# A change to a kernel

A Trainium2 kernel in Tile. Each change is traced through the code before it is run; then its result is given, and at the end why.

## The inputs

From the reference program:

~~~python
D_MODEL = 1024
BATCH = 1
SEQ = 1024
DEPTH = 1
DEC_BATCH = 8
DEC_SEQ = 4
PAST_LEN = 1024
PAGE_SIZE = 128
N_ATT_HEADS = 8
ATT_HEAD_DIM = 64
D_ATT = N_ATT_HEADS * ATT_HEAD_DIM
DILATED_CFGS = ((128, 1), (512, 4), (2048, 16))
WIN_MAX = 2048
SSM_CH = 16
D_SSM = D_MODEL - D_ATT
N_SSM_GROUPS = D_SSM // SSM_CH
SSM_STATE = 64
D_IN = 3 * D_ATT + D_SSM
N_MEM = 256
MEM_HEADS = 4
MEM_HEAD_DIM = D_MODEL // MEM_HEADS
D_FF = -(-8 * D_MODEL // (3 * 256)) * 256
DEEPNORM_ALPHA = (2 * DEPTH) ** 0.25
DEEPNORM_BETA = (8 * DEPTH) ** -0.25
EPS = 1e-5
NEG = -1e30
kernel_name = "hymba_s5_longnet_memxattn_deepnorm_step"
_first_inputs = setup_inputs
_narrow_inputs = setup_inputs
~~~

The reference program's inputs, by name, type and shape:

~~~text
x_prompt: float32 [1, 1024, 1024]
x_sample: float32 [8, 4, 1024]
cache_win_k: float32 [1, 8, 1024, 8, 64]
cache_win_v: float32 [1, 8, 1024, 8, 64]
state_ssm_re: float32 [1, 8, 32, 64]
state_ssm_im: float32 [1, 8, 32, 64]
cache_mem_k: float32 [1, 8, 256, 4, 256]
cache_mem_v: float32 [1, 8, 256, 4, 256]
mem_prompt: float32 [1, 256, 1024]
w_in: float32 [1, 1024, 2048]
g_att: float32 [1, 512]
g_ssm: float32 [1, 512]
ssm_a_re: float32 [1, 32, 64]
ssm_a_im: float32 [1, 32, 64]
ssm_log_dt: float32 [1, 32]
ssm_b_re: float32 [1, 32, 64, 16]
ssm_b_im: float32 [1, 32, 64, 16]
ssm_c_re: float32 [1, 32, 16, 64]
ssm_c_im: float32 [1, 32, 16, 64]
ssm_d: float32 [1, 32, 16]
w_glu: float32 [1, 512, 512]
b_glu: float32 [1, 512]
w_out: float32 [1, 1024, 1024]
ln1_g: float32 [1, 1024]
ln1_b: float32 [1, 1024]
w_mem_q: float32 [1, 1024, 1024]
w_mem_k: float32 [1, 1024, 1024]
w_mem_v: float32 [1, 1024, 1024]
w_mem_o: float32 [1, 1024, 1024]
ln2_g: float32 [1, 1024]
ln2_b: float32 [1, 1024]
w_gate: float32 [1, 1024, 2816]
w_up: float32 [1, 1024, 2816]
w_down: float32 [1, 2816, 1024]
ln3_g: float32 [1, 1024]
ln3_b: float32 [1, 1024]
~~~

## The kernel

This version passes the check below. Parts that the changes do not touch are left out, as marked.

~~~python
import math
from contextlib import ExitStack
import numpy as np
import concourse.bass as bass
import concourse.tile as tile
from concourse import mybir
F32 = mybir.dt.float32
F32R = mybir.dt.float32r
BF16 = mybir.dt.bfloat16
AF = mybir.ActivationFunctionType
OP = mybir.AluOpType
PSUM = bass.MemoryType.PSUM
NP_, NS, T = 1024, 32, 1056
BLK = ((0, 384), (384, 384), (768, 288))
ALPHA = 2.0 ** 0.25
EPS = 1e-5
NEG = -1e30
KSEL = np.array([i for i in range(512) if i % 16 < 4] + list(range(512, 1024)))
NF = 22
DOWN = [(0, 4), (4, 4), (8, 4), (12, 2), (14, 8)]
NC = 2
MO, GU = 50, 58
DN = GU + 2 * NF
def _strips(w):
    k, n = w.shape
    return w.reshape(k // 128, 128, n // 128, 128).transpose(2, 1, 0, 3).reshape(n // 128, 128, k)
def _mov(w):
    k, n = w.shape
    return w.reshape(k // 512, 4, 128, n // 256, 256).transpose(3, 0, 2, 1, 4).reshape(-1, 128, 1024)
def _pairs(w):
    k, n = w.shape
    j = 1024 // k
    return w.reshape(k // 128, 128, n // (128 * j), j, 128).transpose(2, 1, 3, 0, 4).reshape(-1, 128, 1024)
def _weight_stream(i):
    w_in = i["w_in"][0]
    out = [_strips(w_in[:, 1536:2048]), _strips(w_in[:, 0:512]), _strips(w_in[:, 512:1024]),
           _mov(w_in[:, 1024:1536]), _pairs(i["w_glu"][0]), _pairs(i["w_out"][0][512:]),
           _pairs(i["w_out"][0][:512]),
           _strips(i["w_mem_k"][0]), _mov(i["w_mem_v"][0]), _strips(i["w_mem_q"][0]), _strips(i["w_mem_o"][0])]
    g, u, d = _strips(i["w_gate"][0]), _strips(i["w_up"][0]), i["w_down"][0]
    for f in range(NF):
        out += [g[f:f + 1], u[f:f + 1]]
    for f0, nf in DOWN:
        out.append(_pairs(d[f0 * 128:(f0 + nf) * 128]))
    return np.concatenate(out, 0)
def _weights_rel(d):
    w = (d >= 0) & (d <= 128)
    w = w.astype(np.float64) + ((d >= 0) & (d <= 512) & (d % 4 == 0)) + ((d >= 0) & (d <= 2048) & (d % 16 == 0))
    return np.where(w > 0, np.log(np.maximum(w, 1)), NEG).astype(np.float32)
# ... lines 50 to 68 left out
def _pk(v):
    return v.reshape(-1, 128).T
# ... lines 71 to 97 left out
_OUTS = {"yT": (128, 8448), "kT": (512, T), "v": (T, 512), "memkT": (128, 2048), "memv": (128, 2048),
# ... lines 99 to 112 left out
class Body:
    def __init__(self, tc, a, dbg=None, upto=99):
        self.tc, self.nc, self.a = tc, tc.nc, a
        self.dbg, self.upto = dbg or {}, upto
    def dump(self, name, ap):
        if name in self.dbg:
            self.nc.sync.dma_start(self.a["dbg_" + name], ap)
    def const(self, val):
        if val not in self._c:
            t = self.cp.tile([128, 1], F32, name=f"c{len(self._c)}", tag=f"c{len(self._c)}")
            self.nc.vector.memset(t[:], val)
            self._c[val] = t
        return self._c[val]
    def ps(self, w=512):
        self._n += 1
        return self.pp.tile([128, w], F32, name=f"g{self._n}", tag="g", bufs=4)
    def ps2(self, w=512):
        self._n += 1
        return self.pp2.tile([128, w], F32, name=f"s{self._n}", tag="s", bufs=self.nps2)
    def psq(self):
        self._n += 1
        return self.pp2.tile([128, 512], F32, name=f"q{self._n}", tag="q", bufs=2)
    def t(self, pool, shape, tag, dt=F32, bufs=1):
        self._n += 1
        return pool.tile(shape, dt, name=f"{tag}_{self._n}", tag=tag, bufs=bufs)
    def fetch(self):
        i = self.w_f
        if i >= self.limit or i >= len(self.rows):
            return
        r = self.t(self.wp, [128, 1024], "wraw", bufs=2)
        self.nc.scalar.dma_start(r[:], self.a["wst"][self.rows[i]])
        self.w_raw[i] = r
        self.w_f += 1
    def split(self, dst=None):
        i = self.w_s
        if i not in self.w_raw:
            return
        r = self.w_raw.pop(i)
        h, l = dst or (self.t(self.wp, [128, 1024], n, F32R, 4) for n in ("whi", "wlo"))
        self.nc.scalar.copy(h[:], r[:])
        self.nc.vector.tensor_tensor(out=l[:], in0=r[:], in1=h[:], op=OP.subtract)
        self.w[i] = (h, l)
        self.w_s += 1
        self.fetch()
    def prefetch(self, limit, splits):
        self.limit = limit
        self.fetch()
        self.fetch()
        for _ in range(splits):
            self.split()
    def release(self, i):
        del self.w[i]
        self.split()
    def mm3(self, out, wh, wl, xh, xl, start, stop):
        mm = self.nc.tensor.matmul
        mm(out, wh, xh, start=start, stop=False)
        mm(out, wh, xl, start=False, stop=False)
        mm(out, wl, xh, start=False, stop=stop)
    def gemm(self, base, nstrips, x, evac, kt=8, blocks=(0, 1, 2), group=4, rel=2):
        nper = 8 // kt
        for g0 in range(0, nstrips, group):
            gs = range(g0, min(g0 + group, nstrips))
            for b in blocks:
                nb = BLK[b][1]
                for s in gs:
                    wh, wl = self.w[base + s]
                    for j in range(nper):
                        ps = self.ps()
                        for k in range(kt):
                            c = (j * kt + k) * 128
                            xh, xl = x(b, k)
                            self.mm3(ps[:, :nb], wh[:, c:c + 128], wl[:, c:c + 128], xh, xl, k == 0, k == kt - 1)
                        evac(s * nper + j, b, ps)
                    if b == rel:
                        self.release(base + s)
                    yield
    def unit(self, tag):
        return [[self.t(self.ap_, [128, 4, BLK[b][1]], f"{tag}{p}{b}", F32R) for p in "hl"] for b in range(3)]
    def run(self):
        with ExitStack() as st:
            self.body(st)
    def body(self, st):
# ... lines 195 to 200 left out
        pool = lambda name, **kw: tc.tile_pool(name=name, bufs=1, **kw)
# ... lines 202 to 213 left out
    def phase12(self, st):
        tc, nc, a = self.tc, self.nc, self.a
        A = [self.unit("a0"), self.unit("a1")]
        xa = lambda b, k: (A[k // 4][b][0][:, k % 4, :], A[k // 4][b][1][:, k % 4, :])
        scr = lambda name, shape: self.dp.tile(shape, F32, name=name, tag=name)
# ... lines 219 to 225 left out
        self.s_mv = scr("s_mv", [128, 2048])
# ... lines 227 to 233 left out
        with tc.tile_pool(name="ostage", bufs=1) as og:
            self.project(A, xa, og)
        self.rest()
    def project(self, A, xa, og):
        tc, nc, a = self.tc, self.nc, self.a
        def evac_q(n, b, ps):
            off, w = BLK[b]
            w = min(w, 1024 - off)
            r = self.t(og, [128, 384], "stg", bufs=3)
            nc.scalar.activation(r[:, :w].rearrange("p (t r i) -> p t r i", r=4, i=32),
                                 ps[:, :w].rearrange("p (t i r) -> p t r i", r=4, i=32), AF.Copy, scale=0.125)
            if b == 2:
                nc.scalar.activation(self.qs[:, n, :], ps[:, 256:288], AF.Copy, scale=0.125)
            nc.sync.dma_start(self.s_q[n * 128:(n + 1) * 128, off:off + w], r[:, :w])
        def evac_k(n, b, ps):
            off, w = BLK[b]
            r = self.t(og, [128, 384], "stg", bufs=3)
            nc.scalar.copy(r[:, :w], ps[:, :w])
            if b == 2:
                nc.scalar.copy(self.ks[:, n, :], ps[:, 256:288])
            for o in (self.s_k, a["kT"]):
                nc.sync.dma_start(o[n * 128:(n + 1) * 128, off:off + w], r[:, :w])
        def evac_v(r, ch, ps):
            t_ = self.t(og, [128, 384], "stg", bufs=3)
            lo, row = (0, 128 * r) if r < 8 else (96, 1024)
            nc.scalar.copy(t_[lo:, :256], ps[lo:, :256])
            for o in (a["v"], self.s_v):
                nc.sync.dma_start(o[row:row + 128 - lo, 256 * ch:256 * ch + 256], t_[lo:, :256])
        def lhs_x(r, k):
            b, c = (r // 3, 128 * (r % 3)) if r < 8 else (2, 160)
            return tuple(t_[:, k % 4, c:c + 128] for t_ in A[k // 4][b])
        self.nps2 = 2
        with tc.tile_pool(name="ps_a", bufs=1, space=PSUM) as self.pp2, tc.tile_pool(name="ssm_small", bufs=1) as self.sp, tc.tile_pool(name="ssm_part", bufs=1) as sh, \
                tc.tile_pool(name="sample", bufs=1) as sap:
# ... lines 268 to 294 left out
            def evac_u(n, b, ps):
# ... lines 296 to 303 left out
                               ps[:, :w].rearrange("p (c s) -> p c s", s=8))
                if b == 2:
                    for d in (u[:, 0:4, 0:8], u[:, 4:8, 136:144]):
                        nc.scalar.copy(d.rearrange("p t b -> p b t"), ps[:, 256:288].rearrange("p (b t) -> p b t", t=4))
                    nc.sync.dma_start(self.s_u[n * 128:(n + 1) * 128, :], u[:].rearrange("p s c -> p (s c)"))
            self.gemm_n(0, 4, xa, evac_u, group=2)
            self.ssm()
            self.gemm_n(4, 4, xa, evac_q)
            finish = self.sample_attn(sap)
            self.gemm_n(8, 4, xa, evac_k)
            self.gemm_v(12, 2, lhs_x, [8], evac_v, False)
            finish()
        self.nps2 = 4
        self.pp2 = self.st.enter_context(tc.tile_pool(name="ps_b", bufs=1, space=PSUM))
        with tc.tile_pool(name="sq", bufs=1) as self.sqp:
            self.sq = [[self.t(self.sqp, [128, 384], f"sq{h}{b}") for b in range(3)] for h in range(2)]
            self.nc.gpsimd.tensor_copy(out=self.sq[0][2][:, 256:288], in_=self.qsum[:])
            with tc.tile_pool(name="attn_a", bufs=1) as apa, tc.tile_pool(name="attn_p", bufs=1) as self.app:
                self.attn_setup(apa)
                self.gemm_v(12, 2, lhs_x, range(8), evac_v)
                self.load_v(0)
                att = self.attention()
                for _ in self.glu():
                    for _ in range(3):
                        next(att)
                while next(att) < 20:
                    pass
                self.mix0 = self.unit("a0")
                self.split_first()
                for i, _ in enumerate(self.out_ssm()):
                    for _ in range(3):
                        next(att, None)
                for _ in att:
                    pass
            self.out_proj()
    def gemm_v(self, base, nch, lhs, rows, evac, release=True):
        mm = self.nc.tensor.matmul
        for ch in range(nch):
            ws = [self.w[base + 2 * ch + i] for i in range(2)]
            for r in rows:
                ps = self.ps()
                for k in range(8):
                    c = (k % 4) * 256
                    wh, wl = (w[:, c:c + 256] for w in ws[k // 4])
                    xh, xl = lhs(r, k)
                    mm(ps[:, :256], xh, wh, start=k == 0, stop=False)
                    mm(ps[:, :256], xh, wl, start=False, stop=False)
                    mm(ps[:, :256], xl, wh, start=False, stop=k == 7)
                    if release and r == rows[-1] and k % 4 == 3:
                        self.release(base + 2 * ch + k // 4)
                evac(r, ch, ps)
    def load_mem(self, pool, tags, stage):
        nc = self.nc
        m = [[self.t(pool, [128, 4, 256], tags[2 * h + x], F32R) for x in range(2)] for h in range(2)]
        for q in range(4):
            r = self.t(stage, [128, 2, 256], "stg", bufs=3)
            nc.sync.dma_start(r[:, :, :256], self.a["memT"][:, q * 512:(q + 1) * 512].rearrange("p (k n) -> p k n", n=256))
            h, l = (t_[:, 2 * (q % 2):2 * (q % 2) + 2] for t_ in m[q // 2])
            nc.scalar.copy(h, r[:, :, :256])
            nc.vector.tensor_tensor(out=l, in0=r[:, :, :256], in1=h, op=OP.subtract)
        return m
    def evac_mem(self, o1, o2, c, ps, stage):
        r = self.t(stage, [128, 512], "stg", bufs=3)
        self.nc.scalar.copy(r[:, :256], ps[:, :256])
        for o in (o1, o2):
            self.nc.sync.dma_start(o[:, c:c + 256], r[:, :256])
    def gemm_mem(self, pool):
        m = self.load_mem(pool, ("mm0", "mm1", "mm2", "mm3"), pool)
        for s in range(8):
            wh, wl = self.w[26 + s]
            ps = self.ps()
            for k in range(8):
                h, l = (t_[:, k % 4, :] for t_ in m[k // 4])
                self.mm3(ps[:, :256], wh[:, k * 128:k * 128 + 128], wl[:, k * 128:k * 128 + 128], h, l, k == 0, k == 7)
            self.evac_mem(self.a["memkT"], self.s_mk, s * 256, ps, pool)
            self.release(26 + s)
        self.gemm_v(34, 4, lambda r, k: tuple(t_[:, k % 4, 128 * r:128 * r + 128] for t_ in m[k // 4]), range(2),
                    lambda r, ch, ps: self.evac_mem(self.a["memv"], self.s_mv, 1024 * r + 256 * ch, ps, pool))
    def rstd(self, ps, n, y, q, eps=EPS):
        nc = self.nc
        nc.scalar.activation(y[:, :n], ps[:, :n], AF.Abs_reciprocal_sqrt, bias=self.const(eps)[:])
        nc.vector.tensor_tensor(out=q[:, :n], in0=y[:, :n], in1=y[:, :n], op=OP.mult)
        nc.vector.scalar_tensor_tensor(out=q[:, :n], in0=ps[:, :n], scalar=eps, in1=q[:, :n], op0=OP.add, op1=OP.mult)
        nc.vector.scalar_tensor_tensor(out=y[:, :n], in0=q[:, :n], scalar=3.0, in1=y[:, :n], op0=OP.subtract, op1=OP.mult)
        return y
    def add_sq(self, dst, src, first):
        nc = self.nc
        if first:
            nc.scalar.activation(dst, src, AF.Square)
        else:
            q = self.t(self.sqp, [128, 384], "sqt", bufs=1)
            q = q[:, :math.prod(dst.shape[1:])]
            if len(dst.shape) > 2:
                q = q.rearrange("p (a b) -> p a b", a=dst.shape[1])
            nc.scalar.activation(q, src, AF.Square)
            nc.gpsimd.tensor_tensor(out=dst, in0=dst, in1=q, op=OP.add)
    def glu(self):
        tc, nc, a = self.tc, self.nc, self.a
        with tc.tile_pool(name="glu", bufs=1) as gp:
            G, self.mix1 = self.unit("a0"), self.unit("a1")
            gT = self.t(gp, [128, 4, 8, 136], "gT")
            for n in range(4):
                nc.sync.dma_start(gT[:, n].rearrange("p t c -> p (t c)"), self.s_y[n * 128:(n + 1) * 128, :])
            src = []
            for b in range(3):
                off, w = BLK[b]
                w = min(w, 1024 - off)
                c0, c1 = 8 + off // 8, 8 + (off + w) // 8
                s_ = [(slice(0, w), gT[:, :, :, c0:c1].rearrange("p n t c -> p n c t"), 8)]
                if b == 2:
                    s_.append((slice(256, 288), gT[:, :, 0:4, 0:8].rearrange("p n t b -> p n b t"), 4))
                src.append(s_)
                h, l = G[b]
                for n in range(4):
                    for sl, i_, t_ in s_:
                        oh, ol = (x[:, n, sl].rearrange("p (c t) -> p c t", t=t_) for x in (h, l))
                        nc.scalar.copy(oh, i_[:, n])
                        nc.vector.tensor_tensor(out=ol, in0=i_[:, n], in1=oh, op=OP.subtract)
            def evac(n, b, ps):
                nb = BLK[b][1]
                y = sg = self.t(gp, [128, 384], "sig", bufs=2)
                nc.scalar.activation(sg[:, :nb], ps[:, :nb], AF.Tanh, bias=self.vhalf[:, 4 + n:5 + n], scale=0.5)
                for sl, i_, t_ in src[b]:
                    nc.vector.scalar_tensor_tensor(out=y[:, sl].rearrange("p (c t) -> p c t", t=t_),
                                                   in0=sg[:, sl].rearrange("p (c t) -> p c t", t=t_), scalar=1.0,
                                                   in1=i_[:, n], op0=OP.add, op1=OP.mult)
                h, l = (x[:, n, :] for x in self.mix1[b])
                gv = self.vhalf[:, n:n + 1]
                nc.scalar.activation(h, y[:, :nb], AF.Identity, scale=gv)
                nc.vector.scalar_tensor_tensor(out=l, in0=y[:, :nb], scalar=gv, in1=h, op0=OP.mult, op1=OP.subtract)
                self.add_sq(self.sq[1][b][:, :nb], y[:, :nb], n == 0)
            yield from self.gemm(16, 2, lambda b, k: (G[b][0][:, k, :], G[b][1][:, k, :]), evac, kt=4)
    def out_ssm(self):
        tc, nc, a = self.tc, self.nc, self.a
        with tc.tile_pool(name="oz", bufs=1) as zp:
# ... lines 439 to 444 left out
            def evac(n, b, ps):
                off, nb = BLK[b]
                o = slice(8 * off + (n & 6) * nb, 8 * off + (n & 6) * nb + 2 * nb)
                if n % 2 == 0:
                    zt[b] = self.t(zp, [128, 2 * nb], "zt", bufs=3)
                    nc.sync.dma_start(zt[b][:], a["xT"][:, o])
                z = zt[b][:, (n % 2) * nb:(n % 2) * nb + nb]
                t_ = self.t(zp, [128, 384], "ot", bufs=2)[:, :nb]
                nc.vector.tensor_tensor(out=t_, in0=ps[:, :nb], in1=self.sq[1][b][:, :nb], op=OP.mult)
                nc.vector.scalar_tensor_tensor(out=z, in0=z, scalar=ALPHA, in1=t_, op0=OP.mult, op1=OP.add)
                if n % 2:
                    nc.sync.dma_start(self.s_z[:, o], zt[b][:])
            yield from self.gemm(18, 4, lambda b, k: tuple(t_[:, k, :] for t_ in self.mix1[b]), evac, kt=4, group=2)
    def attn_setup(self, ap):
        nc, a = self.nc, self.a
        v, act, g = nc.vector, nc.scalar, nc.gpsimd
        self.mask = self.t(ap, [128, 448], "mask")
        nc.sync.dma_start(self.mask[:], a["mask_p"])
        self.heads, self.vt = {}, {}
        def load(hp):
            self.heads[hp] = [self.t(ap, [128, 1024], n, bufs=2) for n in "QK"]
            for t_, scr in zip(self.heads[hp], (self.s_q, self.s_k)):
                nc.sync.dma_start(t_[:], scr[128 * hp:128 * hp + 128, 0:1024])
        def load_v(hp):
            vn, vf = self.vt[hp] = [self.t(ap, [128, 8, 128], n, bufs=2) for n in ("Vn", "Vf")]
            src = self.s_v[0:1024, 128 * hp:128 * hp + 128]
            nc.sync.dma_start(vn[:], src.rearrange("(k p) d -> p k d", p=128))
            for c in range(2):
                nc.sync.dma_start(vf[:, 4 * c:4 * c + 4], src.rearrange("(g p r) d -> g p r d", p=128, r=4)[c])
        self.load, self.load_v = load, load_v
        load(0)
    def attention(self):
# ... lines 477 to 484 left out
        def scores(h, qt):
# ... lines 486 to 494 left out
            S = self.t(pp, [128, 448], "S", bufs=3)
# ... lines 496 to 503 left out
        def trans(h, qt):
            S = live.pop((h, qt))
# ... lines 506 to 508 left out
            PT = live[h, ~(qt // 2)][:, e]
# ... lines 510 to 520 left out
        def pv(hp, q0):
# ... lines 522 to 539 left out
            for t_ in (0, 1) if q0 else (1,):
                for z in range(2):
                    mm(o4[half(z), :, t_], vn[:, q0 - 1 + 2 * t_, half(z)], pt[z][:, t_, 128 * t_:128 * t_ + 128],
                       start=False, stop=t_ == 1)
            nat = lambda t_, c, n: t_[:, c:c + n].rearrange("p (i r) -> p r i", r=4)
            src = lambda t_, n: ps[:, 0:256].rearrange("p (r x) -> p r x", r=4)[:, :, 32 * t_:32 * t_ + n // 4]
# ... lines 546 to 556 left out
        for i in range(len(steps) + 5):
            if i < len(steps):
                hp, qt, z = steps[i]
                scores(2 * hp + z, qt)
                if hp < 3 and qt == 1 and z:
                    self.load(hp + 1)
                    self.load_v(hp + 1)
            if 0 <= i - 4 < len(steps) and steps[i - 4][1] % 2 and steps[i - 4][2]:
                pv(steps[i - 4][0], steps[i - 4][1] - 1)
            if 0 <= i - 2 < len(steps):
                hp, qt, z = steps[i - 2]
                trans(2 * hp + z, qt)
            yield i
    def split_first(self):
        gv = self.vneg[:, 0:1]
        for b, (off, w) in enumerate(BLK):
            w = min(w, 1024 - off)
            h, l = (x[:, 0, :w] for x in self.mix0[b])
            src = self.o0[:, off:off + w]
            self.nc.scalar.activation(h, src, AF.Identity, scale=gv)
            self.nc.vector.scalar_tensor_tensor(out=l, in0=src, scalar=gv, in1=h, op0=OP.mult, op1=OP.subtract)
        h, l = (x[:, :, 256:288] for x in self.mix0[2])
        self.nc.scalar.copy(h, self.os[:])
        self.nc.vector.tensor_tensor(out=l, in0=self.os[:], in1=h, op=OP.subtract)
    def sample_attn(self, ap):
        nc, a = self.nc, self.a
        v, act, g, mm = nc.vector, nc.scalar, nc.gpsimd, nc.tensor.matmul
        mask, tsel, bsel = (self.t(ap, [128, n], f"sm{n}") for n in (704, 16, 8))
        for d, s in ((mask, a["mask_s"]), (tsel, a["toksel"]), (bsel, a["bsel"])):
            nc.sync.dma_start(d[:], s)
        def load(src, gr, c):
            t_ = [self.t(ap, [128, 512], "skv", bufs=7) for _ in range(4)]
            for b4 in range(4):
                nc.sync.dma_start(t_[b4][:], a[src][4 * gr + b4, c])
            return t_
        def scores(o, n, q, keys):
            for hp in range(4):
                for b4 in range(4):
                    mm(o[32 * b4:32 * b4 + 32, :n], q[:, hp, b4].rearrange("p h t -> p (h t)"), keys(b4, hp),
                       start=hp == 0, stop=hp == 3)
        def masked(gr, j, o, n, s0, m0):
            S, nm = probs[gr][:2]
            v.tensor_tensor_reduce(out=S[:, s0:s0 + n], in0=o, in1=mask[:, m0:m0 + n], scale=-1.0, scalar=3e38,
                                   op0=OP.add, op1=OP.min, accum_out=nm[:, j:j + 1])
        probs = []
        for gr in range(2):
            qb = self.t(ap, [128, 4, 4, 8, 4], "qb", bufs=2)
            g.memset(qb[:], 0.0)
            for hp in range(4):
                for z in range(2):
                    g.tensor_copy(out=qb[64 * z:64 * z + 64, hp, :, 2 * hp + z, :],
                                  in_=self.qs[64 * z:64 * z + 64, hp, 16 * gr:16 * gr + 16].rearrange("p (b t) -> p b t", t=4))
            probs.append((self.t(ap, [128, 672], "sS", bufs=2), self.t(ap, [128, 3], "snm", bufs=2), qb))
            for c in range(5):
                if c % 4 == 0:
                    ps = self.psq()
                kt = load("ckT", gr, c)
                scores(ps[:, 128 * (c % 4):], 128, qb, lambda b4, hp: kt[b4][:, 128 * hp:128 * hp + 128])
                if c >= 3:
                    w = 512 if c == 3 else 128
                    masked(gr, c - 3, ps[:, :w], w, 512 * (c - 3), 512 * (c - 3))
        return lambda: self.sample_finish(ap, probs, load, scores, masked, tsel, bsel)
    def sample_finish(self, ap, probs, load, scores, masked, tsel, bsel):
        nc, a = self.nc, self.a
        v, act, g, mm = nc.vector, nc.scalar, nc.gpsimd, nc.tensor.matmul
        ps = self.psq()
        for gr, (S, nm, qb) in enumerate(probs):
            scores(ps[:, 32 * gr:], 32, qb, lambda b4, hp: self.ks[:, hp, :])
        for gr, (S, nm, qb) in enumerate(probs):
            masked(gr, 2, ps[:, 32 * gr:32 * gr + 32], 32, 640, 640 + 32 * gr)
            D, rD = (self.t(ap, [128, 1], n_, bufs=2) for n_ in ("sD", "srD"))
            v.tensor_tensor(out=nm[:, 0:1], in0=nm[:, 0:1], in1=nm[:, 1:2], op=OP.min)
            v.tensor_tensor(out=nm[:, 0:1], in0=nm[:, 0:1], in1=nm[:, 2:3], op=OP.min)
            act.activation(S[:], S[:], AF.Exp, bias=nm[:, 0:1], scale=-1.0, accum_out=D[:])
            v.reciprocal(out=rD[:], in_=D[:])
            g.tensor_scalar(out=S[:], in0=S[:], scalar1=rD[:], scalar2=1.0, op0=OP.mult, op1=OP.mult)
        for gr, (S, nm, qb) in enumerate(probs):
            PT = self.t(ap, [128, 768], "qb", bufs=2)
            for c in (0, 3):
                ps = self.psq()
                for x in range(3):
                    w = 32 if c + x == 5 else 128
                    nc.tensor.transpose(ps[:w, 128 * x:128 * x + 128], S[:, 128 * (c + x):128 * (c + x) + w], self.ident[:])
                if c == 0:
                    act.copy(PT[:, 0:384], ps[:, 0:384])
                else:
                    v.tensor_copy(out=PT[:, 384:640], in_=ps[:, 0:256])
                    v.tensor_copy(out=PT[:32, 640:768], in_=ps[:32, 256:384])
            po = self.psq()
            for c in range(5):
                vt = load("cv", gr, c)
                for b4 in range(4):
                    mm(po[32 * b4:32 * b4 + 32, :], PT[:, 128 * c + 32 * b4:128 * c + 32 * b4 + 32], vt[b4][:],
                       start=c == 0, stop=False)
            vs = self.t(ap, [128, 512], "skv", bufs=7)
            nc.sync.dma_start(vs[:32], self.s_v[1024:1056, :])
            for b4 in range(4):
                mm(po[32 * b4:32 * b4 + 32, :], PT[:32, 640 + 32 * b4:672 + 32 * b4], vs[:32], start=False, stop=True)
            om = self.t(ap, [128, 512], "sS", bufs=2)
            v.tensor_tensor(out=om[:].rearrange("p (h d) -> p h d", h=8), in0=po[:].rearrange("p (h d) -> p h d", h=8),
                            in1=bsel[:].unsqueeze(2).to_broadcast([128, 8, 64]), op=OP.mult)
            ps = self.psq()
            for hp in range(4):
                mm(ps[:, 16 * hp:16 * hp + 16], om[:, 128 * hp:128 * hp + 128], tsel[:], start=True, stop=True)
            p4 = ps[:, :64].rearrange("p (k t) -> p k t", k=4)
            q4 = self.t(ap, [128, 4, 16], "qb", bufs=2)
            v.tensor_tensor(out=self.os[:, :, 16 * gr:16 * gr + 16], in0=p4,
                            in1=self.vneg[:, 0:4].unsqueeze(2).to_broadcast([128, 4, 16]), op=OP.mult)
            act.activation(q4[:], p4, AF.Square)
            g.tensor_tensor(out=q4[:, 0:2], in0=q4[:, 0:2], in1=q4[:, 2:4], op=OP.add)
            g.tensor_tensor(out=self.qsum[:, 16 * gr:16 * gr + 16], in0=q4[:, 0], in1=q4[:, 1], op=OP.add)
    def add_block(self, z, k, ps, first):
        n = z.shape[2]
        if first:
            self.nc.vector.scalar_tensor_tensor(out=z[:, k], in0=z[:, k], scalar=ALPHA, in1=ps[:, :n], op0=OP.mult, op1=OP.add)
        else:
            self.nc.vector.tensor_tensor(out=z[:, k], in0=z[:, k], in1=ps[:, :n], op=OP.add)
    def sum_block(self, z, k, acc, cut=8):
        n = z.shape[2]
        if k in (1, cut + 1):
            acc.append(self.t(self.lp, [128, 384], "acc" if k == 1 else "acc2", bufs=3 if k == 1 else 1)[:, :n])
        if k not in (0, cut):
            (self.nc.gpsimd if k < cut else self.nc.vector).tensor_tensor(
                out=acc[-1], in0=z[:, k - 1] if k in (1, cut + 1) else acc[-1], in1=z[:, k], op=OP.add)
    def norm(self, z, acc, gcol, bcol, out=None, ydst=None, fine=False):
        nc, n = self.nc, z.shape[2]
        v, act, g, mm = nc.vector, nc.scalar, nc.gpsimd, nc.tensor.matmul
        w = 2 if fine else 4
        parts = [(slice(k, k + w), g if k + w == 8 and not fine else v) for k in range(0, 8, w)]
        ps, mean = self.ps2(), None
        for i, t_ in enumerate(acc):
            mm(ps[:, :n], self.ones[:], t_, start=i == 0, stop=i == len(acc) - 1)
        if not fine:
            mean = self.t(self.lp, [128, 384], "mean")
            act.copy(mean[:, :n], ps[:, :n])
        yield
        sq, wide = [], lambda t_: t_[:, :n].unsqueeze(1).to_broadcast([128, w, n])
        pq = self.ps2()
        for ks, e in parts:
# ... lines 696 to 699 left out
            act.activation(sq[-1], z[:, ks], AF.Square)
            yield
        if fine:
            for i in (0, 2):
# ... lines 704 to 706 left out
        else:
            for q in sq:
                v.tensor_tensor(out=q[:, 0:2], in0=q[:, 0:2], in1=q[:, 2:4], op=OP.add)
            yield
            v.tensor_tensor(out=sq[0][:, 0:2], in0=sq[0][:, 0:2], in1=sq[1][:, 0:2], op=OP.add)
            v.tensor_tensor(out=sq[0][:, 0], in0=sq[0][:, 0], in1=sq[0][:, 1], op=OP.add)
            mm(pq[:, :n], self.ones[:], sq[0][:, 0], start=True, stop=True)
        r = self.t(self.lp, [128, 384], "rs_y")
        self.rstd(pq, n, r, self.t(self.lp, [128, 384], "rs_q"))
        yield
        if ydst is not None and out is None:
            w, parts = 2, [(slice(k, k + 2), v) for k in range(0, 8, 2)]
        for i, (ks, e) in enumerate(parts):
            v.tensor_tensor(out=z[:, ks], in0=z[:, ks], in1=wide(r), op=OP.mult)
            for k in range(ks.start, ks.stop):
# ... lines 722 to 724 left out
                else:
                    act.activation(z[:, k], z[:, k], AF.Identity, bias=bi, scale=sc)
            if out is not None:
                hi, lo = out[i]
                act.copy(hi[:], z[:, ks])
                e.tensor_tensor(out=lo[:], in0=z[:, ks], in1=hi[:], op=OP.subtract)
            if ydst is not None:
                nc.sync.dma_start(ydst[:, ks], z[:, ks])
            yield
    def advance(self, count=1):
        while self.todo and count:
            if next(self.todo[0], self) is self:
                self.todo.pop(0)
            else:
                count -= 1
    def blk_pair(self, b):
        return [tuple(self.t(self.ap_, [128, 4, BLK[b][1]], f"a{h}{p}{b}", F32R) for p in "hl") for h in range(2)]
    def cols(self, src, b):
        off, n = BLK[b]
        return src[:, 8 * off:8 * (off + n)].rearrange("p (k n) -> p k n", n=n)
    def load_z(self, zp, src):
        z = [self.t(zp, [128, 8, n], f"z{off}")[:] for off, n in BLK]
        for b in range(3):
            self.nc.sync.dma_start(z[b], self.cols(src, b))
        return z
    def out_proj(self):
# ... lines 751 to 753 left out
        with tc.tile_pool(name="mv", bufs=1) as mp, tc.tile_pool(name="z1", bufs=1) as zp, \
                tc.tile_pool(name="ln2", bufs=1) as self.lp:
            z = self.load_z(zp, self.s_z)
            R = {}
            def evac(n, b, ps):
                nb = BLK[b][1]
                if b not in R:
                    pr = self.ps2()
                    nc.tensor.matmul(pr[:, :nb], self.ones[:], self.sq[0][b][:, :nb], start=True, stop=True)
                    R[b] = self.t(self.lp, [128, 384], "R", bufs=2)
                    self.rstd(pr, nb, R[b], self.t(self.lp, [128, 384], "rs_q"), EPS / 2)
                t_ = self.t(self.lp, [128, 384], "oa", bufs=2)[:, :nb]
                nc.vector.tensor_tensor(out=t_, in0=ps[:, :nb], in1=R[b][:, :nb], op=OP.mult)
                nc.vector.tensor_tensor(out=z[b][:, n], in0=z[b][:, n], in1=t_, op=OP.add)
                self.sum_block(z[b], n, acc[b])
                if n == 7:
                    x[b] = self.blk_pair(b)
                    self.todo.append(self.norm(z[b], acc[b], 12, 20, x[b], self.cols(self.s_x1, b)))
# ... lines 772 to 775 left out
    def rest(self):
# ... lines 777 to 780 left out
        with tc.tile_pool(name="mq", bufs=1) as qp:
            self.mem_attention(qp, x, xs)
        with tc.tile_pool(name="z2", bufs=1) as zp:
            z = self.load_z(zp, self.s_x1)
            self.hr = self.t(zp, [128, 2, 384], "hr0")
            with tc.tile_pool(name="xc", bufs=1) as xp:
                with tc.tile_pool(name="ln3", bufs=1) as self.lp:
                    self.mem_out(z, xp, x, xs)
                    X = self.gate_up_first(z, xp, x, xs)
                with tc.tile_pool(name="up", bufs=1) as up:
                    self.gate_up(up, X, x[2])
            with tc.tile_pool(name="ln4", bufs=1) as self.lp, tc.tile_pool(name="ffn", bufs=1) as fp:
# ... lines 793 to 795 left out
        def evac(n, b, ps):
            self.add_block(z[b], n, ps, True)
            at = seen[b]
            at.append(n)
            if len(at) > 1:
                if len(at) == 2:
                    acc[b].append(self.t(self.lp, [128, 384], "acc", bufs=3)[:, :BLK[b][1]])
                self.nc.gpsimd.tensor_tensor(out=acc[b][0], in0=z[b][:, at[0]] if len(at) == 2 else acc[b][0],
                                             in1=z[b][:, n], op=OP.add)
            if len(at) < 8:
                self.advance(3)
                return
            x[b] = self.blk_pair(b)
            self.todo.append(self.norm(z[b], acc[b], 28, 36, x[b]))
# ... lines 810 to 812 left out
    def put(self, t_, f, b):
        n = BLK[b][1]
        self.nc.sync.dma_start(self.s_h[f // 2, b][:, f % 2 * n:(f % 2 + 1) * n], t_[:, :n])
# ... lines 816 to 818 left out
        def evac(s, b, ps):
            n = BLK[b][1]
            if s % 2 == 0:
                sil[b] = self.t(self.lp, [128, 384], "sil", bufs=2)
                nc.scalar.activation(sil[b][:, :n], ps[:, :n], AF.Silu)
                self.advance(3)
                return
            nc.vector.tensor_tensor(out=sil[b][:, :n], in0=sil[b][:, :n], in1=ps[:, :n], op=OP.mult)
            self.put(sil[b], s // 2, b)
            if s == 2 * NC - 1 and b == 0:
                self.raw(NC)
            if s == 2 * NC - 1 and b == 1:
                self.todo.append(self.combine(X, xp, z, ("m3", "m4", "m1", "m6", "m7")))
            self.advance(3)
# ... lines 833 to 855 left out
    def raw(self, f):
        if f >= NF:
            return
        pool, tag = ((self.wp, "wraw"), (getattr(self, "up", None), "wru"))[(f - NC) % 2]
        self.raws[f] = [self.t(pool, [128, 1024], tag, bufs=2) for _ in range(2)]
        for i, r in enumerate(self.raws[f]):
            self.nc.sync.dma_start(r[:], self.a["wst"][GU + 2 * f + i])
    def gate_up(self, up, X, x2):
# ... lines 864 to 885 left out
        def product(ps, n, w, xh, xl, first=True):
            for k in range(4):
                c = slice(128 * k, 128 * k + 128)
                for j, (p_, q_) in enumerate(((w[:, 0, c], xh[:, k]), (w[:, 0, c], xl[:, k]), (w[:, 1, c], xh[:, k]))):
                    nc.tensor.matmul(ps[:, :n], p_, q_, start=first and k + j == 0, stop=k == 3 and j == 2,
                                     skip_group_check=not first)
# ... lines 892 to 895 left out
        at = 4
        for f in range(NC, NF):
            U = lambda n: units[f, n]
            def step():
                nonlocal at
                unit(at)
                at += 1
# ... lines 903 to 946 left out
    def down(self, z, fp):
# ... lines 948 to 988 left out
        self.advance(99)
    def gemm_n(self, *args, **kw):
        for _ in self.gemm(*args, **kw):
            pass
    def mem_attention(self, qp, x, xs):
# ... lines 994 to 997 left out
        def evac(n, b, ps):
            nb = BLK[b][1]
            h, l = (t_[:, n % 4, :] for t_ in q[b][n // 4])
            act.activation(h, ps[:, :nb], AF.Copy, scale=1.0 / 16)
            v.scalar_tensor_tensor(out=l, in0=ps[:, :nb], scalar=1.0 / 16, in1=h, op0=OP.mult, op1=OP.subtract)
            if b == 2:
                act.activation(qsm[:, n, :], ps[:, 256:288], AF.Copy, scale=1.0 / 16)
# ... lines 1005 to 1008 left out
        bsel = self.t(qp, [128, 8], "bsel")
# ... lines 1010 to 1020 left out
        K = lambda d: tuple(t_[:, 256 * (d % 4):256 * (d % 4) + 256] for t_ in kv[d // 4])
        V = lambda kt, d: tuple(t_[:, 128 * d:128 * d + 128] for t_ in kv[2 + kt])
# ... lines 1023 to 1025 left out
        def softmax(ps, tag):
            S = self.t(qp, [128, 256], tag, bufs=4)
            nm, D, rD = (self.t(qp, [128, 1], n_, bufs=4) for n_ in ("nm", "D", "rD"))
            v.tensor_tensor_reduce(out=S[:], in0=ps[:, :256], in1=zero[:], scale=-1.0, scalar=3e38, op0=OP.add, op1=OP.min,
                                   accum_out=nm[:])
            act.activation(S[:], S[:], AF.Exp, bias=nm[:], scale=-1.0, accum_out=D[:])
            v.reciprocal(out=rD[:], in_=D[:])
            return S, rD
        def scores(h, qt):
            b, c = qt // 3, 128 * (qt % 3)
            ps = self.ps2()
            for d in range(2):
                k = 2 * h + d
                qh, ql = (t_[:, k % 4, c:c + 128] for t_ in q[b][k // 4])
                self.mm3(ps[:, :256], qh, ql, *K(k), d == 0, d == 1)
            S, rD = softmax(ps, "S")
            g.tensor_scalar(out=S[:], in0=S[:], scalar1=rD[:], scalar2=1.0, op0=OP.mult, op1=OP.mult)
            live[h, qt] = S
        def trans(h, qt):
            b, c = qt // 3, 128 * (qt % 3)
            S = live.pop((h, qt))
            if c == 0:
                pts[h, b] = [self.t(qp, [128, 2, 384], n, F32R, 2) for n in ("PTh", "PTl")]
            ps = self.ps()
            for kt in range(2):
                nc.tensor.transpose(ps[:, 128 * kt:128 * kt + 128], S[:, 128 * kt:128 * kt + 128], self.ident[:])
            hi, lo = (t_[:, :, c:c + 128] for t_ in pts[h, b])
            p2 = ps[:, :256].rearrange("p (k n) -> p k n", k=2)
            act.copy(hi, p2)
            v.tensor_tensor(out=lo, in0=p2, in1=hi, op=OP.subtract)
        def pv(h, b):
            n = min(BLK[b][1], 1024 - BLK[b][0])
            ph, pl = pts.pop((h, b))
            for d in range(2):
                ps = self.ps()
                for kt in range(2):
                    self.mm3(ps[:, :n], *V(kt, 2 * h + d), ph[:, kt, :n], pl[:, kt, :n], kt == 0, kt == 1)
                k = 2 * h + d
                oh, ol = (t_[:, k % 4, :n] for t_ in x[b][k // 4])
                act.copy(oh, ps[:, :n])
                v.tensor_tensor(out=ol, in0=ps[:, :n], in1=oh, op=OP.subtract)
        def sample():
            po = self.ps2()
            for b in range(8):
# ... lines 1070 to 1087 left out
                PT = self.t(qp, [128, 256], "PTs", bufs=2)
# ... lines 1089 to 1123 left out
        for _ in fill:
            pass
        self.prefetch(MO + 12 + 2 * NC, 4)
    def cmul(self, e, o_re, o_im, a_re, a_im, b_re, b_im, t1, t2):
        tt = e.tensor_tensor
        tt(out=t1, in0=a_re, in1=b_re, op=OP.mult)
        tt(out=t2, in0=a_im, in1=b_im, op=OP.mult)
        tt(out=o_re, in0=t1, in1=t2, op=OP.subtract)
        tt(out=t1, in0=a_re, in1=b_im, op=OP.mult)
        tt(out=t2, in0=a_im, in1=b_re, op=OP.mult)
        tt(out=o_im, in0=t1, in1=t2, op=OP.add)
# ... lines 1135 to 1149 left out
    def ssm(self):
        nc, a, sp, sh = self.nc, self.a, self.sp, self.sh
        H_ = lambda tag, shape: self.t(sh, list(shape), tag)
        v, g, act, mm = nc.vector, nc.gpsimd, nc.scalar, nc.tensor.matmul
        tt, ts, stt = v.tensor_tensor, v.tensor_scalar, v.scalar_tensor_tensor
        S = lambda tag, shape=(128, 16): self.t(sp, list(shape), tag)
# ... lines 1156 to 1166 left out
        ts(out=k[:], in0=th[:], scalar1=1.0 / (2 * math.pi), scalar2=12582912.0, op0=OP.mult, op1=OP.add)
        ts(out=k[:], in0=k[:], scalar1=12582912.0, scalar2=None, op0=OP.subtract)
        c1 = 6.28125
        c2 = float(np.float32(round((2 * math.pi - c1) * 2 ** 20) / 2 ** 20))
# ... lines 1171 to 1179 left out
        PW = S("pw", (128, 9, 2, 16))
        QW = S("qw", (128, 8, 2, 16))
# ... lines 1182 to 1191 left out
        v.reciprocal(out=den[:], in_=den[:])
        ts(out=nr[:], in0=PW[:, 1, 0, :], scalar1=-1.0, scalar2=None, op0=OP.add)
        ni = PW[:, 1, 1, :]
        for o, p, q, op in ((cr, (nr[:], ar), (ni, ai), OP.add), (ci, (ni, ar), (nr[:], ai), OP.subtract)):
# ... lines 1196 to 1199 left out
        BB = S("bb", (128, 17, 2, 16))
# ... lines 1201 to 1206 left out
        for m, w in ((PW, ((2, 1, 1), (3, 2, 2), (5, 4, 4))), (QW, ((1, 0, 1), (2, 1, 2), (4, 3, 4)))):
            if m is QW:
                v.tensor_copy(out=QW[:, 0], in_=PW[:, 8])
            for o, s, cnt in w:
                base = o - s - (m is QW)
                B = lambda ri: m[:, s:s + 1, ri, :].to_broadcast([128, cnt, 16])
                self.cmul(v, m[:, o:o + cnt, 0, :], m[:, o:o + cnt, 1, :], m[:, base:base + cnt, 0, :],
                          m[:, base:base + cnt, 1, :], B(0), B(1), t1[:, :cnt], t2[:, :cnt])
        nq = S("nq", (128, 8, 16))
        ts(out=nq[:], in0=QW[:, :, 1, :], scalar1=-1.0, scalar2=None, op0=OP.mult)
        n4 = S("n4")
        ts(out=n4[:], in0=PW[:, 4, 1, :], scalar1=-1.0, scalar2=None, op0=OP.mult)
        self.PW = PW
        self.dump("pw", PW[:].rearrange("p n r g -> p (n r g)"))
        H = lambda tag, shape: self.t(sh, list(shape), tag)
        for qf in range(2):
# ... lines 1223 to 1234 left out
                        (v, CA[:, l2, 0], pw(1, 9), cx(cim), pw(0, 9), cx(cre), OP.subtract, 9),
                        (g, CA[:, l2, 1], pw(1, 9), cx(cre), pw(0, 9), cx(cim), OP.add, 9)):
                    m1, m2 = (d1, d2) if e is v else (p1, p2)
                    e.tensor_tensor(out=m1[:, :, :cnt], in0=p_, in1=q_, op=OP.mult)
                    e.tensor_tensor(out=m2[:, :, :cnt], in0=x_, in1=y_, op=OP.mult)
                    e.tensor_tensor(out=o, in0=m1[:, :, :cnt], in1=m2[:, :, :cnt], op=op)
            ET, U = H("ET", (128, 8, 2, 128)), H("U", (128, 16, 144))
            su = self.s_u[:].rearrange("(g h) (s c) -> h g s c", h=16, s=8)
            for i in range(8):
                nc.sync.dma_start(U[16 * i:16 * i + 16], su[:, 16 * qf:16 * qf + 16, 7 - i, :])
            for q in range(4):
                ps = self.ps2()
                for j in range(4):
# ... lines 1248 to 1260 left out
                           CA[z:z + 64, gl, ri, 0:8].rearrange("p n h -> p (n h)"), start=ri == 0, stop=ri == 1)
            act.copy(kp[:, :, 7:15, :].rearrange("p q n h -> p q (n h)"), ps[:, :512].rearrange("p (q x) -> p q x", q=4))
            v.tensor_tensor(out=kp[:, :, 7, :], in0=kp[:, :, 7, :], in1=dd[:, 4 * qf:4 * qf + 4, :], op=OP.add)
            for j in range(4):
                nc.sync.dma_start(self.s_kp[qf].rearrange("h (q j) x -> h q j x", j=4)[:, :, j, :],
                                  kp[32 * j:32 * j + 16].rearrange("p q n h -> p q (n h)"))
            HX = H("HX", (128, 8, 2, 145))
            h0 = bc[:, 1024:1280].rearrange("p (r g b) -> p g r b", r=2, g=16)
            g.tensor_copy(out=HX[:, :, :, 0:8], in_=h0[:, gs])
            g.memset(HX[:, :, :, 8:9], 0.0)
            for gl in range(8):
                ps = self.ps2()
                for ri in range(2):
# ... lines 1274 to 1277 left out
            M = H("ET", (128, 16, 128))
            for i in range(8):
                nc.sync.dma_start(M[16 * i:16 * i + 16], self.s_kp[qf, :, :, 16 * i:16 * i + 128])
            X = HX[:, :, :, 9:137].rearrange("p g r (J j) -> p g r J j", j=8)
            qa = lambda e_: e_[:, gs].unsqueeze(2)
            m1, m2 = S("w1", (128, 8, 2, 16)), S("w2", (128, 8, 2, 16))
            def step(dst, src, are, aim, naim, w):
                b1 = are.unsqueeze(2).unsqueeze(3).to_broadcast([128, 8, 2, w])
                tt(out=m1[:, :, :, :w], in0=src, in1=b1, op=OP.mult)
                tt(out=m2[:, :, 0, :w], in0=src[:, :, 1], in1=naim.unsqueeze(2).to_broadcast([128, 8, w]), op=OP.mult)
                tt(out=m2[:, :, 1, :w], in0=src[:, :, 0], in1=aim.unsqueeze(2).to_broadcast([128, 8, w]), op=OP.mult)
                tt(out=dst, in0=dst, in1=m1[:, :, :, :w], op=OP.add)
                tt(out=dst, in0=dst, in1=m2[:, :, :, :w], op=OP.add)
# ... lines 1291 to 1301 left out
                                        in1=q_[:, :, g4].rearrange("p n g -> p g n").unsqueeze(2)
                                        .to_broadcast([128, 4, 15, 7]), op=OP.mult)
                    d_ = X[:, l4, ri, 1:16, 0:7]
                    e.tensor_tensor(out=d_, in0=d_, in1=w_[0][:], op=OP.add)
                    e.tensor_tensor(out=d_, in0=d_, in1=w_[1][:], op=OP.add)
            nc.sync.dma_start(a["st"][:, gs], HX[:, :, :, 136:145])
            Y = H("Bs", (128, 16, 136))
            for g0 in range(0, 8, 3):
                pz = [self.ps2(), self.ps2()]
                cnt = min(3, 8 - g0)
                for x_ in range(cnt):
                    for z in range(2):
                        gl, o = 2 * (g0 + x_) + z, pz[z][:, 136 * x_:136 * x_ + 136]
                        mm(o, M[:, gl, :], U[:, gl, 0:136], start=True, stop=False)
                    for ri in range(2):
                        for z in range(2):
                            zs, o = slice(64 * z, 64 * z + 64), pz[z][:, 136 * x_:136 * x_ + 136]
                            mm(o, CA[zs, g0 + x_, ri, 1:9].rearrange("p n h -> p (n h)"), HX[zs, g0 + x_, ri, 0:136],
                               start=False, stop=ri == 1)
                for z in range(2):
                    act.activation(Y[:].rearrange("p (g z) c -> p z g c", z=2)[:, z, g0:g0 + cnt, :],
# ... lines 1323 to 1326 left out
def kernel(**inputs):
    import concourse.bacc as _bacc
    from concourse.bass_utils import run_bass_kernel_spmd as _run
    arrays = _lay({k: np.asarray(v) for k, v in inputs.items()})
    nc = _bacc.Bacc("TRN2", target_bir_lowering=False, num_devices=1)
    aps = {k: nc.dram_tensor(f"in_{k}_dram", v.shape, F32, kind="ExternalInput").ap() for k, v in arrays.items()}
    for i, (k, shape) in enumerate(_OUTS.items()):
        aps[k] = nc.dram_tensor(f"out_{i}_dram", shape, F32, kind="ExternalOutput").ap()
    with tile.TileContext(nc, schedule_with_timeline_sim=True) as tc:
        Body(tc, aps).run()
    r = _run(nc, [{f"in_{k}_dram": v for k, v in arrays.items()}], core_ids=[0])
    return _unlay({k: r.results[0][f"out_{i}_dram"] for i, k in enumerate(_OUTS)})
~~~

## The check

Each version is built for the chip and then run in the instruction-level simulator with its race detector on. The run must end, and the outputs must be finite and agree with the reference within bounds. A version can fail by a data race, a semaphore race, a deadlock, NaN or inf, wrong values, a read of memory that it has not written, or a refusal by the build. The simulator fills memory that was never written with NaN and refuses most reads of bytes that still belong to an earlier tile. Tile gives a tile its slot at its first write; tiles of one tag take their slots in the order in which the code first writes them, while other ready work may be reordered; a deadlock over slots is found when the kernel is built.

## Change 1, to the kernel above

~~~diff
--- before.py
+++ after.py
@@ -307,12 +307,24 @@
                         nc.scalar.copy(d.rearrange("p t b -> p b t"), ps[:, 256:288].rearrange("p (b t) -> p b t", t=4))
                     nc.sync.dma_start(self.s_u[n * 128:(n + 1) * 128, :], u[:].rearrange("p s c -> p (s c)"))
             self.gemm_n(0, 4, xa, evac_u, group=2)
-            self.ssm()
-            self.gemm_n(4, 4, xa, evac_q)
-            finish = self.sample_attn(sap)
-            self.gemm_n(8, 4, xa, evac_k)
-            self.gemm_v(12, 2, lhs_x, [8], evac_v, False)
-            finish()
+            ssm = self.ssm()
+            next(ssm)
+            def between(work, *at):
+                for i, _ in enumerate(work):
+                    for n, gen in at:
+                        if i in n:
+                            next(gen, None)
+            between(self.gemm(4, 4, xa, evac_q), ((0, 4), ssm))
+            sample = self.sample_attn(sap)
+            between(self.gemm(8, 4, xa, evac_k), (range(1, 11), sample), ((5, 10), ssm))
+            finish = self.sample_finish(*next(sample))
+            between(self.gemm_v(12, 2, lhs_x, [8], evac_v, False), ((0,), finish), ((1,), ssm))
+            between(self.gemm_v(12, 1, lhs_x, range(8), evac_v), (range(8), finish))
+            for i, _ in enumerate(finish):
+                if i == 2:
+                    next(ssm, None)
+            for _ in ssm:
+                pass
         self.nps2 = 4
         self.pp2 = self.st.enter_context(tc.tile_pool(name="ps_b", bufs=1, space=PSUM))
         with tc.tile_pool(name="sq", bufs=1) as self.sqp:
@@ -320,7 +332,8 @@
             self.nc.gpsimd.tensor_copy(out=self.sq[0][2][:, 256:288], in_=self.qsum[:])
             with tc.tile_pool(name="attn_a", bufs=1) as apa, tc.tile_pool(name="attn_p", bufs=1) as self.app:
                 self.attn_setup(apa)
-                self.gemm_v(12, 2, lhs_x, range(8), evac_v)
+                for _ in self.gemm_v(14, 1, lhs_x, range(8), lambda r, ch, ps: evac_v(r, 1, ps)):
+                    pass
                 self.load_v(0)
                 att = self.attention()
                 for _ in self.glu():
@@ -352,6 +365,7 @@
                     if release and r == rows[-1] and k % 4 == 3:
                         self.release(base + 2 * ch + k // 4)
                 evac(r, ch, ps)
+                yield
     def load_mem(self, pool, tags, stage):
         nc = self.nc
         m = [[self.t(pool, [128, 4, 256], tags[2 * h + x], F32R) for x in range(2)] for h in range(2)]
@@ -377,8 +391,9 @@
                 self.mm3(ps[:, :256], wh[:, k * 128:k * 128 + 128], wl[:, k * 128:k * 128 + 128], h, l, k == 0, k == 7)
             self.evac_mem(self.a["memkT"], self.s_mk, s * 256, ps, pool)
             self.release(26 + s)
-        self.gemm_v(34, 4, lambda r, k: tuple(t_[:, k % 4, 128 * r:128 * r + 128] for t_ in m[k // 4]), range(2),
-                    lambda r, ch, ps: self.evac_mem(self.a["memv"], self.s_mv, 1024 * r + 256 * ch, ps, pool))
+        for _ in self.gemm_v(34, 4, lambda r, k: tuple(t_[:, k % 4, 128 * r:128 * r + 128] for t_ in m[k // 4]), range(2),
+                             lambda r, ch, ps: self.evac_mem(self.a["memv"], self.s_mv, 1024 * r + 256 * ch, ps, pool)):
+            pass
     def rstd(self, ps, n, y, q, eps=EPS):
         nc = self.nc
         nc.scalar.activation(y[:, :n], ps[:, :n], AF.Abs_reciprocal_sqrt, bias=self.const(eps)[:])
@@ -615,7 +630,8 @@
                 if c >= 3:
                     w = 512 if c == 3 else 128
                     masked(gr, c - 3, ps[:, :w], w, 512 * (c - 3), 512 * (c - 3))
-        return lambda: self.sample_finish(ap, probs, load, scores, masked, tsel, bsel)
+                yield
+        yield ap, probs, load, scores, masked, tsel, bsel
     def sample_finish(self, ap, probs, load, scores, masked, tsel, bsel):
         nc, a = self.nc, self.a
         v, act, g, mm = nc.vector, nc.scalar, nc.gpsimd, nc.tensor.matmul
@@ -630,6 +646,8 @@
             act.activation(S[:], S[:], AF.Exp, bias=nm[:, 0:1], scale=-1.0, accum_out=D[:])
             v.reciprocal(out=rD[:], in_=D[:])
             g.tensor_scalar(out=S[:], in0=S[:], scalar1=rD[:], scalar2=1.0, op0=OP.mult, op1=OP.mult)
+        yield
+        yield
         for gr, (S, nm, qb) in enumerate(probs):
             PT = self.t(ap, [128, 768], "qb", bufs=2)
             for c in (0, 3):
@@ -648,6 +666,7 @@
                 for b4 in range(4):
                     mm(po[32 * b4:32 * b4 + 32, :], PT[:, 128 * c + 32 * b4:128 * c + 32 * b4 + 32], vt[b4][:],
                        start=c == 0, stop=False)
+                yield
             vs = self.t(ap, [128, 512], "skv", bufs=7)
             nc.sync.dma_start(vs[:32], self.s_v[1024:1056, :])
             for b4 in range(4):
@@ -665,6 +684,7 @@
             act.activation(q4[:], p4, AF.Square)
             g.tensor_tensor(out=q4[:, 0:2], in0=q4[:, 0:2], in1=q4[:, 2:4], op=OP.add)
             g.tensor_tensor(out=self.qsum[:, 16 * gr:16 * gr + 16], in0=q4[:, 0], in1=q4[:, 1], op=OP.add)
+            yield
     def add_block(self, z, k, ps, first):
         n = z.shape[2]
         if first:
@@ -1238,6 +1258,7 @@
                     e.tensor_tensor(out=m1[:, :, :cnt], in0=p_, in1=q_, op=OP.mult)
                     e.tensor_tensor(out=m2[:, :, :cnt], in0=x_, in1=y_, op=OP.mult)
                     e.tensor_tensor(out=o, in0=m1[:, :, :cnt], in1=m2[:, :, :cnt], op=op)
+            yield
             ET, U = H("ET", (128, 8, 2, 128)), H("U", (128, 16, 144))
             su = self.s_u[:].rearrange("(g h) (s c) -> h g s c", h=16, s=8)
             for i in range(8):
@@ -1264,6 +1285,7 @@
             for j in range(4):
                 nc.sync.dma_start(self.s_kp[qf].rearrange("h (q j) x -> h q j x", j=4)[:, :, j, :],
                                   kp[32 * j:32 * j + 16].rearrange("p q n h -> p q (n h)"))
+            yield
             HX = H("HX", (128, 8, 2, 145))
             h0 = bc[:, 1024:1280].rearrange("p (r g b) -> p g r b", r=2, g=16)
             g.tensor_copy(out=HX[:, :, :, 0:8], in_=h0[:, gs])
@@ -1305,6 +1327,7 @@
                     e.tensor_tensor(out=d_, in0=d_, in1=w_[0][:], op=OP.add)
                     e.tensor_tensor(out=d_, in0=d_, in1=w_[1][:], op=OP.add)
             nc.sync.dma_start(a["st"][:, gs], HX[:, :, :, 136:145])
+            yield
             Y = H("Bs", (128, 16, 136))
             for g0 in range(0, 8, 3):
                 pz = [self.ps2(), self.ps2()]
~~~

### Trace

1. The diff, hunk by hunk.
   - `project`: `ssm`, `sample_attn`, `sample_finish` and `gemm_v` become generators, stepped by `between`. `gemm_v(12, 2, ...)` over rows 0..7 splits into `gemm_v(12, 1, ...)` inside the `ps_a` scope and `gemm_v(14, 1, ...)` after `attn_setup`.
   - `gemm_v`: one `yield` per row. PSUM tag `g`, weight tags `whi`/`wlo`.
   - `gemm_mem`: drains its `gemm_v`.
   - `sample_attn`: one `yield` per `c`, then a tuple. Tags `qb`, `sS`, `snm`, `skv`, `q`.
   - `sample_finish`: two bare yields, one per `c`, one per group.
   - `ssm`: three yields per `qf`. Pools `ssm_small` and `ssm_part`, PSUM tag `s`.

2. Does every generator run to its end? `ssm` yields 3 times in each of 2 `qf` trips, 6 in all, so 7 calls finish it. `next(ssm)` is call 1, stopping after `CA` of qf 0. `gemm(4, 4, ...)` has one group of 4 strips and 3 blocks, so i runs 0..11. Values 0 and 4 give calls 2 (`kp` stored) and 3 (`st` stored). In the k gemm, 5 and 10 give call 4 (`Y` of qf 0, then `CA` of qf 1) and call 5. The row-8 `gemm_v` has 2 chunks of one row, so i = 0, 1, and i = 1 is call 6. `if i == 2:` is call 7, the last `Y`; its StopIteration is swallowed by `next(ssm, None)`. The final `for _ in ssm` finds nothing left.

3. Does `next(sample)` return the tuple? The `yield` stands inside `for c in range(5)` under `for gr in range(2)`, giving 10 bare yields. `range(1, 11)` makes exactly 10 calls, all within i = 0..11. The eleventh call reaches `yield ap, probs, load, scores, masked, tsel, bsel`, seven values that match the parameters of `sample_finish`. A None there would have failed at the unpacking, but the counts agree.

4. Count `finish`: 2 + 2·(5 + 1) = 14 yields. The row-8 loop makes 1 call and the 8-row loop 8, so 9 are used: two bare, five `c` of group 0, its end, and c = 0 of group 1. The `enumerate(finish)` loop sees 5 more, i = 0..4, so i = 2 does occur and the generator ends. `os` and `qsum` are therefore fully written before `in_=self.qsum[:]` is traced.

5. Are the sample inputs written first? `qb` reads `self.qs`, written under `if b == 2` in `evac_q`; the q gemm is wholly traced before `sample_attn` starts. The first step of `finish` reads `self.ks` after the whole k gemm. It runs at i = 0 of the row-8 loop, before chunk 1, but until its yield it touches only `ks`, `S`, `nm` and the mask. `self.s_v[1024:1056, :]` is read on the call after c = 4 of group 0, call 8 of `finish`, which falls in the 8-row loop. Both chunks of row 8 were stored by then: `row = 1024`, columns 0..255 and 256..511. The read depends on those stores through the DRAM tile, so it finds the complete rows.

6. Which weights are live? The row-8 pass needs `self.w[12]` to `self.w[15]`. Releases of 8..11 at b = 2 of the k gemm allow 12..15 to be split, four pairs for `bufs` 4, and release is False on row 8. `gemm_v(12, 1, ...)` takes 12 and 13 and releases them at r = 7, k = 3 and k = 7, each after its last matmul, so 16 and 17 are split into freed slots. `gemm_v(14, 1, ...)` uses base 14 with ch = 0, thus 14 and 15, and the lambda passes chunk 1 to `evac_v`, which stores columns 256..511. All eight rows of both chunks are stored before `self.load_v(0)`. No pair is read after its release, and 16 stands ready for `glu`.

7. Could interleaving cause a slot deadlock? That requires a tile whose later use follows, in code order, the first write of another tile needing its slot. Tag `g`: the bank is evacuated before `yield`. Tag `s`: the printed `ssm` stretches evacuate each `ps2` tile before their yields, and neither sample routine calls `ps2`. Tag `q`: only the sample code uses it. Across a yield `sample_attn` holds one `ps`, and `finish` holds `po` with no new `psq` until `po` is read into `om`. The next group's `ps`, `ps`, `po`, `ps` rotate through two slots.

8. SBUF tags: `skv` has 7 slots; a `load` takes 4, so the next has three free plus one released by the previous group of matmuls, traced earlier. `sS` carries S0 and S1; `om` of group 0 takes S0's place after its transposes. `qb` goes qb0, qb1, PT0, q4, PT1, q4, with both `qb` tiles last read in the first step. `stg` tiles finish inside their own evac. `ssm_part` tags keep one consumer and its old order: `M = H("ET", ...)` follows ET's last use, `Y` takes `Bs`, and `CA` of qf 1 comes after `Y` of qf 0. Every slot waits on earlier code only, which leaves no cycle, including through the in-order `sync` queue.

9. Can PSUM accumulation be disturbed? The Trainium skill on PSUM says a first matmul clears written-bits only over its own bank and quadrants. `po` accumulates across yields with `start=c == 0`, while intervening matmuls write `g`, `s` or the other `q` bank, and live tiles do not share a bank. In `sample_attn`, four `c` share one bank with a fresh start each; earlier groups there are already complete, and clearing bits leaves data intact. The sums survive.

10. Scope and space: 4 + 2 + 2 banks make the 8 available, and `finish` and `ssm` both end before `ps_a` closes. `og` spans both halves of the v projection, and no tile or pool is added, so there is no growth to sum. New `A` units in `glu` are written after `gemm_v(14, 1, ...)`, the last reader of `A`.

11. Remaining callers: `gemm_v` in `gemm_mem` is now drained by a `for`. The generator locals of `ssm` (`X`, `CA`, `HX`, `step`) persist across yields, so no late binding replaces them. Parts of `ssm` and its `s_y` store are left out; their order within the generator is unchanged.

12. The riskiest new access is `vs` reading `s_v` rows 1024..1055 in the midst of the projection. It is closed by the row-8 `between` being drained before the loop that reaches it. Yield counts, weight slots and bank lifetimes all come out consistent, so the forecast is a pass, with residual risk in the unprinted `ssm` lines.

Verdict before the run: it passes the check (chance of passing: 87 in 100).

### Result

The version passed the check. It also gave the right result on a Trainium2 chip.

## Why change 1 passed

A near version produced NaN or inf:

~~~text
NonfiniteError: s_v_92 has 8192 nan elements, 50%
~~~

From that version to this one:

~~~diff
--- before.py
+++ after.py
@@ -319,6 +319,6 @@
             between(self.gemm(8, 4, xa, evac_k), (range(1, 11), sample), ((5, 10), ssm))
             finish = self.sample_finish(*next(sample))
-            between(self.gemm_v(12, 1, lhs_x, [8, *range(8)], evac_v), ((1,), ssm), (range(9), finish))
-            between(self.gemm_v(14, 1, lhs_x, [8], lambda r, ch, ps: evac_v(r, 1, ps), False), ((0,), finish))
+            between(self.gemm_v(12, 2, lhs_x, [8], evac_v, False), ((0,), finish), ((1,), ssm))
+            between(self.gemm_v(12, 1, lhs_x, range(8), evac_v), (range(8), finish))
             for i, _ in enumerate(finish):
                 if i == 2:
~~~

The place where this change breaks most easily is `nc.sync.dma_start(vs[:32], self.s_v[1024:1056, :])`, which reads all 512 columns of the sample rows in the midst of the v projection. `sample_finish` reaches it on its eighth call, after two bare yields and five `c` yields of group 0. What keeps it right is `between(self.gemm_v(12, 2, lhs_x, [8], evac_v, False), ((0,), finish), ((1,), ssm))`: both chunks of row 8 are stored there, while `finish` is called once. Calls 2 to 9 fall in the `range(8)` loop, so the read comes at i = 6.

The near version ran `gemm_v(12, 1, ..., [8, *range(8)], ...)` with `(range(9), finish)`. Call 8 came at i = 7, when only columns 0 to 255 of row 8 had been stored; the chunk-1 store stood in the `gemm_v(14, 1, ...)` line after it. The missing part is 32 × 256 = 8192 elements, half of 32 × 512, exactly the message's "8192 nan elements, 50%" for the 32 rows of `s_v` that are read. The rule comes from the task's check: the simulator fills unwritten memory with NaN. Tile orders a read after writes already traced; a store traced later cannot supply it.

The trace in hindsight. The forecast was right. Steps 5 and 12 decided it: they count `finish` to call 8 and place both row-8 stores before it. One statement is false: step 5, "it touches only `ks`, `S`, `nm` and the mask"; the first call also reads `qb`, writes a `psq` bank and writes `D` and `rD`. None of these needs chunk 1, so the conclusion stands. Steps 7, 8 and 11 rested partly on left-out lines of `ssm` (tag `s` evacuation, the last use of `ET`, the `s_y` store). The pass settles those doubts for the build and the simulator, and the chip gave the right result too.

To carry over. When a routine is cut into generators stepped from other loops, count the call on which each DRAM scratch read is traced, and check that the stores to every column it reads were traced before that call.
